# A change to a kernel

A Trainium2 kernel in Tile. Each change is traced through the code before it is run; then its result is given, and at the end why.

## The inputs

From the reference program:

~~~python
D_MODEL = 1024
BATCH = 1
SEQ = 256
DEPTH = 2
N_HEADS = 16
HEAD_DIM = 64
ATTN_DIM = N_HEADS * HEAD_DIM
ROT_DIM = HEAD_DIM // 4
ROPE_THETA = 500000.0
D_FF = 2816
FFN_RESIDUAL_WEIGHT = 0.5
N_A_LAYERS = DEPTH // 2
N_B_LAYERS = DEPTH - N_A_LAYERS
DILATION_PAIRS = ((128, 1), (512, 4), (2048, 16))
MOBA_BLOCK = 256
MOBA_TOPK = 3
MOBA_Q_CHUNK = 32
RMS_EPS = 1e-6
kernel_name = 'hybrid_dilated_moba_yoco'
_drawn_inputs = setup_inputs
def setup_inputs(seed: int = 0) -> dict:
    key = jax.random.key(seed)
    ks = jax.random.split(key, 18)
    f32 = jnp.float32
    def w(k, shape, fan_in):
        return jax.random.normal(k, shape, f32) * (fan_in ** -0.5)
    def gain(k, shape):
        return 1.0 + 0.02 * jax.random.normal(k, shape, f32)
    return {
        'x': jax.random.normal(ks[0], (BATCH, SEQ, D_MODEL), f32),
        'ffn1_norm': gain(ks[1], (DEPTH, D_MODEL)),
        'ffn1_w_gate': w(ks[2], (DEPTH, D_MODEL, D_FF), D_MODEL),
        'ffn1_w_up': w(ks[3], (DEPTH, D_MODEL, D_FF), D_MODEL),
        'ffn1_w_down': w(ks[4], (DEPTH, D_FF, D_MODEL), D_FF),
        'mix_norm': gain(ks[5], (DEPTH, D_MODEL)),
        'ffn2_norm': gain(ks[6], (DEPTH, D_MODEL)),
        'ffn2_w_gate': w(ks[7], (DEPTH, D_MODEL, D_FF), D_MODEL),
        'ffn2_w_up': w(ks[8], (DEPTH, D_MODEL, D_FF), D_MODEL),
        'ffn2_w_down': w(ks[9], (DEPTH, D_FF, D_MODEL), D_FF),
        'a_w_qkv': w(ks[10], (N_A_LAYERS, D_MODEL, 3 * ATTN_DIM), D_MODEL),
        'a_w_o': w(ks[11], (N_A_LAYERS, ATTN_DIM, D_MODEL), ATTN_DIM),
        'kv_norm': gain(ks[12], (D_MODEL,)),
        'kv_w': w(ks[13], (D_MODEL, 2 * ATTN_DIM), D_MODEL),
        'b_w_q': w(ks[14], (N_B_LAYERS, D_MODEL, ATTN_DIM), D_MODEL),
        'b_w_o': w(ks[15], (N_B_LAYERS, ATTN_DIM, D_MODEL), ATTN_DIM),
        'final_norm': gain(ks[16], (D_MODEL,)),
    }
def setup_inputs(seed=0):
    import zlib
    import numpy as np
    out = dict(_drawn_inputs(seed))
    spreads = {}
    factors = {'ffn1_norm': 4.464,
     'mix_norm': 6.527,
     'ffn2_norm': 5.076,
     'kv_norm': 8.0,
     'final_norm': 2.859}
    for name, (base, spread) in spreads.items():
        noise = np.random.default_rng([zlib.crc32(name.encode()), seed]).standard_normal(out[name].shape)
        drawn = base * np.exp(spread * noise) if base else spread * noise
        out[name] = __import__('jax').numpy.asarray(drawn.astype(out[name].dtype))
    for name, factor in factors.items():
        out[name] = (out[name] * factor).astype(out[name].dtype)
    return out
~~~

## The kernel

This version passes the check below. Parts that the changes do not touch are left out, as marked.

~~~python
from contextlib import ExitStack
import numpy as np
import concourse.bass as bass
import concourse.tile as tile
from concourse import mybir
from concourse.masks import make_identity
from concourse._compat import with_exitstack
F32 = mybir.dt.float32
F32R = mybir.dt.float32r
AF = mybir.ActivationFunctionType
ALU = mybir.AluOpType
P = 128
S = 256
NT = S // P
D = 1024
KD = D // P
F = 2816
KF = F // P
H = 16
DH = 64
HG = 4
NG = H // HG
ROT = 16
HALF = ROT // 2
Q = 32
LEAD = 4
EPS = 1e-6
SCALE = DH ** -0.5
BIG = 1e30
GAINS = [("ffn1_norm", 0), ("mix_norm", 0), ("ffn2_norm", 0), ("kv_norm", None),
         ("ffn1_norm", 1), ("mix_norm", 1), ("ffn2_norm", 1)]
LAST_O = ("o", H // 2 - 1)
GX = len(GAINS) * KD
HOMES = ("mk", "gf", "qk", "qk", "pT", "kx6", "kx4", "kx2", "kx0")
# ... lines 35 to 56 left out
def trunk(ctx: ExitStack, tc: tile.TileContext, a: dict, out: bass.AP):
    nc = tc.nc
    PS = bass.MemoryType.PSUM
    const = ctx.enter_context(tc.tile_pool(name="const", bufs=1))
    rawp = ctx.enter_context(tc.tile_pool(name="rawp", bufs=5))
    wp = ctx.enter_context(tc.tile_pool(name="wp", bufs=7))
    xp = ctx.enter_context(tc.tile_pool(name="xp", bufs=1))
    ap_ = ctx.enter_context(tc.tile_pool(name="ap", bufs=22))
    ep = ctx.enter_context(tc.tile_pool(name="ep", bufs=5))
    pp = ctx.enter_context(tc.tile_pool(name="pp", bufs=2))
    sp = ctx.enter_context(tc.tile_pool(name="sp", bufs=4))
    accp = ctx.enter_context(tc.tile_pool(name="accp", bufs=5, space=PS))
    trp = ctx.enter_context(tc.tile_pool(name="trp", bufs=3, space=PS))
    aside = ctx.enter_context(tc.tile_pool(name="aside", bufs=1, space=bass.MemoryType.DRAM))
    def atile(shape, dt=F32, name="a"):
        return ap_.tile(shape, dt, tag="a", name=name)
    def acc(name):
        return accp.tile([P, 512], F32, tag="acc", name=name)
    def flat(ap):
        return ap.rearrange("p c n -> p (c n)")
    def parts_of(hi, lo, src, scale=1.0, later=None):
        def rest():
            if isinstance(scale, float):
                return first, nc.vector.tensor_sub(lo, src, hi.bitcast(F32))
            return first, nc.vector.scalar_tensor_tensor(lo, src, scale, hi.bitcast(F32), op0=ALU.mult, op1=ALU.subtract)
        first = nc.scalar.activation(hi, src, AF.Copy, scale=scale)
        (later or (lambda call: call()))(rest)
    def etile(name, dt=F32):
        return ep.tile([P, S], dt, tag="e", name=name)
    def trt(name):
        return trp.tile([P, 512], F32, tag="tr", name=name)
    both = const.tile([P, GX + KD * S], F32, name="gains_hT")
    gT, hT = both[:, :GX], both[:, GX:].rearrange("p (k s) -> p k s", s=S)
    def load_x(engine, k, end):
        cols = slice(GX + k * S if k else 0, GX + end * S)
        engine.dma_start(both[:, cols], a["gains_xT"][:, cols])
    early = rawp.tile([P, 2, 2, 512], F32, tag="raw", name="raw_0")
# ... lines 94 to 101 left out
    mean = const.tile([P, 1], F32, name="mean")
    nc.vector.memset(mean, 1.0 / D)
    expo = const.tile([P, 1], F32, name="expo")
    nc.vector.memset(expo, -0.5)
    def table(func, after):
        scrap = sp.tile([P, 1], F32, tag="scrap", name="scrap")
        nc.scalar.activation(scrap, after, func, scale=0.0)
    table(AF.Silu, expo)
    ident = const.tile([P, P], F32, name="ident")
    make_identity(nc, ident)
    blocks_mean = const.tile([P, P], F32, name="blocks_mean")
    same = const.tile([P, Q], F32, name="same")
# ... lines 114 to 119 left out
    rot = const.tile([P, NT, 2, ROT], F32, name="rot")
    def load_mask(i):
        mask = xp.tile([P, 3 * P], F32, tag="mk", name=f"mask_{i}")
        nc.sync.dma_start(mask, a["masks"][i])
        return mask
    marks, loads = {}, []
    def queued(p):
        stack = ExitStack()
        for ins in marks.get(p, ()):
            stack.enter_context(tc.issue_after(ins.ins))
        return stack
    def unit(name, k, n, srcs, behind=()):
        raw = rawp.tile([P, k, n], F32, tag="raw", name=f"raw_{name}")
# ... lines 133 to 136 left out
        for j in range(0, k, 1024 // n):
            kk = min(1024 // n, k - j)
            wh = wp.tile([P, kk, n], F32R, tag="wh", name=f"wh_{name}_{j}")
            wl = wp.tile([P, kk, n], F32R, tag="wl", name=f"wl_{name}_{j}")
# ... lines 141 to 147 left out
    def rows(w, k0, k, c0, n):
        return w[k0 * P:(k0 + k) * P, c0:c0 + n].rearrange("(k p) n -> p k n", p=P)
    def product(accs, xh, xl, ws, first, last):
        for ac, (wh, wl) in zip(accs, ws):
            nc.tensor.matmul(ac, xh, wh, start=first, stop=False)
        for ac, (wh, wl) in zip(accs, ws):
            nc.tensor.matmul(ac, xh, wl, start=False, stop=False)
        for ac, (wh, wl) in zip(accs, ws):
            nc.tensor.matmul(ac, xl, wh, start=False, stop=last)
    def products_t(acs, wss, xs, first, last, between=None):
        for ac, ws in zip(acs, wss):
            for i, ((wh, wl), x) in enumerate(zip(ws, xs)):
                nc.tensor.matmul(ac, wh, flat(x), start=first and i == 0, stop=False)
            if between is not None:
                between()
                between = None
        for ac, ws in zip(acs, wss):
            for i, ((wh, wl), x) in enumerate(zip(ws, xs)):
                nc.tensor.matmul(ac[:, :S], wl, x[:, 0, :], start=False, stop=last and i == len(ws) - 1)
    twos = {}
    def gain(k, gi, name, tag="x"):
        if tag == "x":
            if k % 2 == 0:
                twos[name] = xp.tile([P, 2, 2, S], F32R, tag=f"xx{k // 2}", name=f"x_{name}_{k}")
            x = twos[name][:, k % 2]
        else:
            x = xp.tile([P, 2, S], F32R, tag=f"{tag}{k}", name=f"x_{name}_{k}")
        g = gT[:, gi * KD + k:gi * KD + k + 1]
        parts_of(x[:, 0, :], x[:, 1, :], hT[:, k, :], g)
        return x
    def by_token(xs):
        return [lambda k, t=t: tuple(xs[k][:, i, t * P:(t + 1) * P] for i in range(2)) for t in range(NT)]
    class Norm:
        def __init__(self, gi, name):
            self.gi, self.name, self.x, self.late, self.col, self.row = gi, name, [], [], None, None
        def block(self, k):
            self.scale(k)
            self.square(k)
        def scale(self, k):
            self.x.append(gain(k, self.gi, self.name))
        def square(self, k):
            if k % 2:
                self.two_squares(k - 1)
        def two_squares(self, k):
            sq = atile([P, 2, S], name=f"sq_{self.name}_{k}")
            nc.scalar.activation(sq, hT[:, k:k + 2, :], AF.Square)
            if k:
                nc.vector.tensor_add(self.two, self.two, sq)
            else:
                self.two = sq
            if k == KD - 2:
                self.ss = sp.tile([P, S], F32, tag="ss", name=f"ss_{self.name}", bufs=1)
                nc.vector.tensor_add(self.ss, self.two[:, 0], self.two[:, 1])
        def finish(self):
            ps = trt(f"col_{self.name}")
            for t in range(NT):
                nc.tensor.matmul(ps[:, t:t + 1], self.ss[:, t * P:(t + 1) * P], mean, start=True, stop=True)
            v = sp.tile([P, NT], F32, tag="var", name=f"v_{self.name}")
            marks[self.name] = [nc.vector.tensor_scalar_add(v, ps[:, :NT], EPS)]
            r = sp.tile([P, NT], F32, tag="rms", name=f"c_{self.name}")
            nc.gpsimd.tensor_tensor(r, v, expo.to_broadcast([P, NT]), op=ALU.pow)
            self.col = [r[:, t:t + 1] for t in range(NT)]
        def fold(self):
            turned = etile(f"t_{self.name}")
            nc.vector.transpose(turned, self.ss)
            self.part = sp.tile([P, S // Q], F32, tag="part", name=f"part_{self.name}")
            nc.vector.tensor_reduce(self.part, turned.rearrange("p (c j) -> p c j", j=Q), axis=mybir.AxisListType.X,
                                    op=ALU.add)
        def gather(self):
            ps = trt(f"row_{self.name}")[:, :S // Q]
            nc.tensor.matmul(ps, blocks_mean, self.part, start=True, stop=True)
            v = sp.tile([P, S // Q], F32, tag="vars", name=f"w_{self.name}")
            marks[self.name] = [nc.vector.tensor_scalar_add(v, ps, EPS)]
            self.root = sp.tile([P, S // Q], F32, tag="root", name=f"d_{self.name}")
            nc.gpsimd.tensor_tensor(self.root, v, expo.to_broadcast([P, S // Q]), op=ALU.pow)
        def total(self):
            def small(n):
                return sp.tile([P, S // Q], F32, tag="small", name=f"{n}_{self.name}", bufs=6)
            half, pair, quarter, all_, self.var = [small(n) for n in ("half", "pair", "quarter", "all", "w")]
            for to, of in ((0, 1), (1, 0)):
                nc.scalar.activation(half[to * DH:(to + 1) * DH], self.part[of * DH:(of + 1) * DH], AF.Copy)
            nc.vector.tensor_add(pair, self.part, half)
            for to in range(P // Q):
                of = to ^ 1
                nc.scalar.activation(quarter[to * Q:(to + 1) * Q], pair[of * Q:(of + 1) * Q], AF.Copy)
            nc.vector.tensor_add(all_, pair, quarter)
            marks[self.name] = [nc.vector.tensor_scalar(self.var, all_, 1.0 / D, EPS, op0=ALU.mult, op1=ALU.add)]
        def rooted(self):
            self.root = sp.tile([P, S // Q], F32, tag="root", name=f"d_{self.name}")
            nc.gpsimd.tensor_tensor(self.root, self.var, expo.to_broadcast([P, S // Q]), op=ALU.pow)
        def columns(self):
            r = sp.tile([P, NT], F32, tag="rms", name=f"c_{self.name}")
            for b in range(P // Q):
                own = slice(b * Q, (b + 1) * Q)
                nc.gpsimd.tensor_copy(r[own], self.root[own, b::P // Q])
            self.col = [r[:, t:t + 1] for t in range(NT)]
        def no_product(self):
            self.fold()
            self.total()
            self.rooted()
            self.columns()
        def halved(self):
            half = sp.tile([P, NT], F32, tag="half", name=f"h_{self.name}")
            for t in range(NT):
                nc.gpsimd.tensor_scalar(half[:, t:t + 1], self.col[t], 0.5, None, op0=ALU.mult)
            return [half[:, t:t + 1] for t in range(NT)]
        def spread(self):
            self.row = sp.tile([P, S], F32, tag="row", name=f"r_{self.name}", bufs=1)
            nc.vector.transpose(self.row.rearrange("p (c j) -> p c j", j=Q),
                                self.root.rearrange("p (c o) -> p c o", o=1).to_broadcast([P, S // Q, Q]))
        def xs(self):
            return by_token(self.x)
    class Agenda:
        def __init__(self):
            self.now, self.calls = 0.0, []
        def after(self, wait, call, *args):
            self.calls.append((self.now + wait, call, args))
            self.calls.sort(key=lambda c: c[0])
        def soon(self, call):
            self.after(0.7, call)
        def run_next(self):
            at, call, args = self.calls.pop(0)
            self.now = max(self.now, at)
            call(*args)
        def run(self, steps):
            for cost in steps:
                if cost is None:
                    self.run_next()
                    continue
                self.now += cost
                while self.calls and self.calls[0][0] <= self.now:
                    self.run_next()
    class Pieces:
        def __init__(self, specs, beside):
            self.specs, self.raws, self.parts, self.rest, self.behind = specs, [], [], [], None
            self.beside = list(beside)
        def load(self, u):
            while len(self.raws) <= min(u, len(self.specs) - 1):
                name, k, n, srcs = self.specs[len(self.raws)]
                raw = rawp.tile([P, k, n], F32, tag="raw", name=f"raw_{name}")
                for dst, src in srcs:
                    loads.append(nc.sync.dma_start(raw if dst is None else raw[:, :, dst], src))
                self.raws.append(raw)
                for call in self.beside[len(self.raws) - 1:len(self.raws)]:
                    call()
        def split(self, i):
            end = 2 * len(self.specs)
            while len(self.parts) <= min(i, end - 1):
                m = len(self.parts)
                u, j = divmod(m, 2)
                self.load(u + 2)
                name, k, n, _ = self.specs[u]
                k //= 2
                raw = self.raws[u][:, j * k:j * k + k]
                wh, wl = [wp.tile([P, k, n], F32R, tag=tag, name=f"{tag}_{name}_{j}") for tag in ("wh", "wl")]
                nc.scalar.activation(wh, raw, AF.Copy)
                self.parts.append([(wh[:, r, :], wl[:, r, :]) for r in range(k)])
                self.rest.append(lambda wl=wl, raw=raw, wh=wh: nc.vector.tensor_sub(wl, raw, wh.bitcast(F32)))
                with queued(self.behind):
                    while len(self.rest) > (m < end - 1):
                        self.rest.pop(0)()
        def __getitem__(self, i):
            return self.get(i)
        def get(self, i, lead=LEAD):
            self.split(i + lead)
            return self.parts[i]
    def joined(ac, name, s=None):
        s = etile(f"j_{name}") if s is None else s
        nc.scalar.activation(s, ac[:, S:], AF.Copy)
        nc.vector.tensor_add(s, ac[:, :S], s)
        return s
    def quarter_sums(x, hi, lo, name):
        q = atile([P, 4, P], name=f"q_{name}")
        x = x.rearrange("p a (t n) -> p (a t) n", n=P)
        nc.vector.tensor_sub(q[:, :2], x[:, 0::3], x[:, 1:2].to_broadcast([P, 2, P]))
        nc.vector.tensor_add(q[:, 2], q[:, 1], x[:, 0])
        nc.vector.tensor_sub(q[:, 3], x[:, 2], q[:, 2])
        rest = []
        parts_of(hi, lo, flat(q), later=rest.append)
        return rest
    def ffn_blocks(name, wg, wu, norm, first=None, beside=(), sums=None, queue=()):
        blocks, pairs, rest = [], {}, []
        def weights(f, n):
            j = 2 * f + 2 * (n == "u")
            return unit(f"{name}_{n}{f}", KD, S, [(None, rows(wu if n == "u" else wg, 0, KD, f * P, S))], queue[j:j + 2])
        def both(f, pair):
            acs = [acc(f"{name}_{n}{f}") for n in "gu"]
            cols = slice(f % 2 * P, (f % 2 + 1) * P)
            products_t(acs, [[(wh[:, cols], wl[:, cols]) for wh, wl in w] for w in pair], norm.x, True, True)
            return acs
        def four(f, pair):
            acs = [(trt if n == "u" and (i or f % 4) else acc)(f"{name}_{n}{f + i}") for n in "gu" for i in range(2)]
            cols = [slice(i * P, (i + 1) * P) for i in range(2)]
            products_t(acs, [[(wh[:, c], wl[:, c]) for wh, wl in w] for w in pair for c in cols], norm.x, True, True)
            return acs
        def close(f, gate, up, g=None, u=None):
            g = joined(gate, f"{name}_g{f}") if g is None else g
            nc.vector.tensor_mul(g, g, norm.row)
            nc.scalar.activation(g, g, AF.Silu)
            u = joined(up, f"{name}_u{f}") if u is None else u
            pair = f // 2
            if sums is not None and pair in sums:
                if f % 2 == 0:
                    pairs[pair] = atile([P, 2, S], name=f"act2_{name}_{f}")
                prod = pairs[pair][:, f % 2]
            else:
                prod = g
            nc.vector.tensor_mul(prod, g, u)
            x = atile([P, 2, S], F32R, name=f"act_{name}_{f}")
            parts_of(x[:, 0], x[:, 1], prod)
            while rest:
                rest.pop(0)()
            if prod is not g and f % 2:
                rest.extend(quarter_sums(pairs.pop(pair), *sums[pair], f"{name}_{f}"))
            blocks.append(x)
            latest.append(x)
        done = []
        def close_all():
            if done and norm.row is None:
                norm.spread()
                if norm.col is None:
                    norm.columns()
            for i, (f, *args) in enumerate(done[2:], 2):
                if len(args) == 2:
                    done[i] = early_joined(f, args)
            for args in done[:2]:
                close(*args)
            del done[:2]
        def early_joined(f, acs):
            return (f, *acs, *[joined(ac, f"{name}_{n}{f}", atile([P, 2, S], name=f"j_{name}_{n}{f}")[:, 0])
                               for n, ac in zip("gu", acs)])
        def opening():
            acs = [[(trt if 2 * i + j < 3 else acc)(f"{name}_{n}{i}") for j, n in enumerate("gu")] for i in range(4)]
            parts = []
            def split(raw, k, cols=slice(0, 512), by=2):
                wh, wl = parts[k]
                for i in range(0, 2, by):
                    nc.scalar.activation(wh[:, i:i + by, cols], raw[:, i:i + by, cols], AF.Copy)
                nc.vector.tensor_sub(wl[:, :, cols], raw[:, :, cols], wh[:, :, cols].bitcast(F32))
            def step(fs, *ks):
                sums = [(i, n) for i in fs for n in range(2)]
                wss = [[(wh[:, n, i * P:(i + 1) * P], wl[:, n, i * P:(i + 1) * P]) for wh, wl in parts[ks[0]:ks[-1] + 1]]
                       for i, n in sums]
                products_t([acs[i][n] for i, n in sums], wss, norm.x[ks[0]:ks[-1] + 1], ks[0] == 0, ks[-1] == KD - 1,
                           norm.gather if fs[0] == 3 else None)
            for k in range(KD):
                if k % 2 == 0:
                    raws = rawp.tile([P, 2, 2, 512], F32, tag="raw", name=f"raw_{k}") if k else early
                raw = raws[:, k % 2]
                parts.append([wp.tile([P, 2, 512], F32R, tag=tag, name=f"{tag}_0_{k}") for tag in ("wh", "wl")])
# ... lines 398 to 451 left out
    def left_sums(pairs, homes):
        sums, halves = {}, []
        assert len(pairs) <= len(homes)
        for i, home in zip(pairs, homes):
            if home in ("mk", "gf"):
                parts = xp.tile([P, 2, 512], F32R, tag=home, name=f"left_{i}")
                sums[i] = (parts[:, 0], parts[:, 1])
            elif home == "qk":
                if not halves:
                    both = ap_.tile([P, 2, 2, 512], F32R, tag=home, name=f"left_{i}", bufs=2)
                    halves += [both[:, 0], both[:, 1]]
                parts = halves.pop(0)
                sums[i] = (parts[:, 0], parts[:, 1])
            elif home == "pT":
                sums[i] = tuple(pp.tile([P, 512], F32R, tag=home, name=f"left_{i}_{j}") for j in range(2))
            else:
                sums[i] = tuple(xp.tile([P, 512], F32R, tag=f"{home[:2]}{int(home[2]) + j}", name=f"left_{i}_{j}")
                                for j in range(2))
        return sums
    latest = []
    class RightSums:
        def __init__(self, name, w, groups):
            self.kept, self.copies, self.moves = {}, [], []
            rows_of = w.rearrange("(i k p) (c n) -> k c p i n", k=2, p=P, n=512)
            for pairs in groups:
                m, step = len(pairs), max(pairs[-1] - pairs[0], 1)
                home = aside.tile([P, m, 4, 512], F32, tag=f"right_{name}{pairs[0]}", name=f"right_{name}{pairs[0]}")
                s00, s01, s10, s11 = [rows_of[k, c][:, pairs[0]:pairs[-1] + 1:step] for k in range(2) for c in range(2)]
                a, c, d, b = [home[:, :, j] for j in range(4)]
                self.copies += [(a, s00), (c, s11), (b, s11), (d, s10)]
                self.moves += [(a, s01), (c, s01), (b, a), (d, b)]
                self.kept.update({i: home[:, j] for j, i in enumerate(pairs)})
        def copy(self):
            if self.copies:
                with tc.issue_after(loads[-1].ins):
                    nc.sync.dma_start(*self.copies.pop(0))
        def add(self):
            if self.moves:
                to, of = self.moves.pop(0)
                nc.gpsimd.dma_start(to, of, accum_op=ALU.add)
        def paced(self):
            scrap = sp.tile([P, 1], F32, tag="scrap", name="scrap")
            mark = nc.gpsimd.tensor_copy(scrap, latest[-1][:, 0, 0:1].bitcast(F32))
            with tc.issue_after(mark.ins):
                self.add()
    class MadeSums:
        def __init__(self, name, w, pairs):
            home = aside.tile([P, len(pairs), 4, 512], F32, tag=f"made_{name}", name=f"made_{name}")
            self.w, self.name, self.todo, self.ready = w, name, list(enumerate(pairs)), []
            self.home, self.kept = home, {i: home[:, j] for j, i in enumerate(pairs)}
        def load(self):
            j, i = self.todo.pop(0)
            parts = [atile([P, 512], name=f"made_{self.name}{i}_{n}") for n in range(4)]
            with tc.issue_after(loads[-1].ins):
                for n, part in enumerate(parts):
                    k, c = divmod(n, 2)
                    nc.sync.dma_start(part, self.w[(2 * i + k) * P:(2 * i + k + 1) * P, c * 512:(c + 1) * 512])
            self.ready.append((j, parts))
        def make(self):
            j, (b11, b12, b21, b22) = self.ready.pop(0)
            nc.vector.tensor_add(b11, b11, b12)
            nc.vector.tensor_add(b12, b22, b12)
            nc.vector.tensor_add(b22, b11, b22)
            nc.vector.tensor_add(b21, b22, b21)
            for n, part in enumerate((b11, b12, b21, b22)):
                nc.gpsimd.dma_start(self.home[:, j, n], part)
    def made(sums, loads_at, makes_at):
        calls = {}
        for at in loads_at:
            calls.setdefault(at, []).append(sums.load)
        for at in makes_at:
            calls.setdefault(at, []).insert(0, sums.make)
        return {at: lambda run=run: [call() for call in run] for at, run in calls.items()}
    def spaced(copies, adds):
        calls = {}
        for at, sums in copies:
            calls.setdefault(at, []).append(sums.copy)
        for at, sums in adds:
            calls.setdefault(at, []).append(sums.paced)
        return {at: lambda run=run: [call() for call in run] for at, run in calls.items()}
    def together(*tables):
        calls = [dict(enumerate(t)) if not isinstance(t, dict) else t for t in tables]
        def run(f):
            for t in calls:
                if f in t:
                    t[f]()
        return [lambda f=f: run(f) for f in range(KF // 2)]
    def ffn(name, layer, which, norm, after, first=None, beside=(), homes=HOMES, fast=(), queue=(), kept={}, calls={}):
        wg, wu, wd = (a[f"ffn{which}_w_{n}"][layer] for n in ("gate", "up", "down"))
        sums = left_sums(fast, homes)
        blocks = ffn_blocks(name, wg, wu, norm, first, together(beside, calls), sums, queue)
        if which == 1:
            table(AF.Exp, blocks[-1][:, 0, 0:1].bitcast(F32))
        down(f"{name}_d", wd, blocks, sums, kept, norm.halved(), after)
    def quartered(name, w, acts, sums, kept, collected, tail=2):
        blocks = [[tuple(x[:, i, t * P:(t + 1) * P] for i in range(2)) for x in acts] for t in range(NT)]
        c11, c12, m1, m5, m7 = [acc(f"dn_{name}_{n}") for n in ("11", "12", "m1", "m5", "m7")]
        c21, m6, c22 = [trt(f"dn_{name}_{n}") for n in ("21", "m6", "22")]
        begun = set()
        def add(n, ac, x, ws, last=False):
            product([ac], *x, [ws], n not in begun, last)
            begun.add(n)
        def split(n, src):
            k = src.shape[1]
            wh, wl = [wp.tile([P, k, 512], F32R, tag=tag, name=f"{tag}_{name}_{n}") for tag in ("wh", "wl")]
            nc.scalar.activation(wh, src, AF.Copy)
            nc.vector.tensor_sub(wl, src, wh.bitcast(F32))
            return [(wh[:, i, :], wl[:, i, :]) for i in range(k)]
        def load(i):
            raw = rawp.tile([P, 4, 512], F32, tag="raw", name=f"raw_{name}_{i}")
            if i in kept:
                nc.sync.dma_start(raw[:, :2], rows(w, 2 * i, 2, 0, 512))
                nc.sync.dma_start(raw[:, 2], w[(2 * i + 1) * P:(2 * i + 2) * P, 512:])
                right = rawp.tile([P, 4, 512], F32, tag="raw", name=f"raw_{name}_{i}r")
                nc.sync.dma_start(right, kept[i])
                b11, b21 = split(f"{i}a", raw[:, :2])
                b22, = split(f"{i}b", raw[:, 2:3])
                ta, tc = split(f"{i}c", right[:, :2])
                td, tb = split(f"{i}d", right[:, 2:])
                return b11, b21, b22, ta, tc, tb, td
            nc.sync.dma_start(raw.rearrange("p (k c) n -> p k (c n)", k=2), rows(w, 2 * i, 2, 0, D))
            if i not in sums:
                return split(f"{i}a", raw[:, :2]) + split(f"{i}b", raw[:, 2:])
            n = 2 * (sorted(set(sums) - set(kept)).index(i) % 2)
            ac, bd = [xp.tile([P, 2, 512], F32, tag=f"xx{n + j}", name=f"sum_{name}_{i}{('ac', 'bd')[j]}") for j in range(2)]
            nc.vector.tensor_add(ac, raw[:, 0::3], raw[:, 1:2].to_broadcast([P, 2, 512]))
            nc.vector.tensor_add(bd[:, 0], ac[:, 0], raw[:, 3])
            nc.vector.tensor_add(bd[:, 1], bd[:, 0], raw[:, 2])
            b11, b21 = split(f"{i}a", raw[:, 0::2])
            b22, = split(f"{i}b", raw[:, 3:])
            ta, tc = split(f"{i}c", ac)
            tb, td = split(f"{i}d", bd)
            return b11, b21, b22, ta, tc, tb, td
        def fast(i, ws):
            b11, b21, b22, ta, tc, tb, td = ws
            l7, l5, l6, l3 = [tuple(v[:, j * P:(j + 1) * P] for v in sums[i]) for j in range(4)]
            x = [[blocks[t][2 * i + k] for k in range(2)] for t in range(NT)]
            last = i == max(sums)
            for n, ac, left, right in (("1", m1, x[0][0], b11), ("11", c11, x[0][1], b21), ("12", c12, l3, b22),
                                       ("5", m5, l5, ta), ("7", m7, l7, tc), ("6", m6, l6, tb),
                                       ("21", c21, x[1][1], td)):
                add(n, ac, left, right, last and len(n) == 1)
        def collect():
            a, b, c, d = [atile([P, 512], name=f"co_{name}_{n}") for n in "abcd"]
            nc.scalar.activation(a, m1, AF.Copy)
            nc.vector.tensor_sub(b, m6, a)
            nc.vector.tensor_sub(c, m7, b)
            nc.vector.tensor_sub(b, b, m5)
            nc.vector.scalar_tensor_tensor(d, m5, -1.0, c, op0=ALU.mult, op1=ALU.subtract)
            return [[a, b], [c, d]]
        quarters = [[("11", c11), ("12", c12)], [("21", c21), ("22", c22)]]
        pairs = KF // 2
        ahead, held = [load(0)], []
        for i in range(pairs):
# ... lines 606 to 608 left out
            if i in sums:
                fast(i, ws)
                if i == max(sums):
                    collected(collect())
            elif i < pairs - tail:
                for k in range(2):
                    for t in range(NT):
                        for c in range(2):
                            add(*quarters[t][c], blocks[t][2 * i + k], ws[2 * k + c])
            else:
                held += [(2 * i + k, ws[2 * k:2 * k + 2]) for k in range(2)]
        def close(t, c, cols=slice(0, 512), ac=None, between=None):
            n = quarters[t][c][0] if ac is None else "end"
            whole = quarters[t][c][1] if ac is None else ac
            to = whole[:, :cols.stop - cols.start]
            for j, (k, ws) in enumerate(held):
                add(n, to, blocks[t][k], tuple(v[:, cols] for v in ws[c]), k == KF - 1)
                if between is not None and j == len(held) - 2:
                    between()
            return whole
        return close
    def down(name, w, acts, sums, kept, cols, norm):
        outs = []
        def collected(shared):
            for t in range(NT):
                for part in shared[t]:
                    nc.scalar.activation(part, part, AF.Copy, scale=cols[t])
            outs.extend(shared)
        close = quartered(name, w, acts, sums, kept, collected)
        def turn(c, half):
            tr = trt(f"dt_{name}_{c}_{half}")
            for i in range(2):
                for t in range(NT):
                    at = i * S + t * P
                    nc.tensor.transpose(tr[:, at:at + P], outs[t][c][:, (2 * half + i) * P:(2 * half + i + 1) * P], ident)
            d = 4 * c + 2 * half
            h = hT[:, d:d + 2, :]
            nc.vector.tensor_add(h, tr.rearrange("p (k s) -> p k s", s=S), h)
            for i in range(2):
                norm.block(d + i)
        def turn_first():
            for half in range(2):
                turn(0, half)
        for c in range(2):
            for t in range(NT):
                ac = close(t, c, between=turn_first if (t, c) == (0, 1) else None)
                nc.vector.scalar_tensor_tensor(outs[t][c], ac, cols[t], outs[t][c], op0=ALU.mult, op1=ALU.add)
        norm.late += [lambda half=half: turn(1, half) for half in range(2)]
    def down_last(name, w, acts, sums, kept, h, cols, part, after):
        def collected(shared):
            for t in range(NT):
                for c in range(2):
                    nc.vector.scalar_tensor_tensor(h[t][c], shared[t][c], cols[t], h[t][c], op0=ALU.mult, op1=ALU.add)
        close = quartered(name, w, acts, sums, kept, collected)
        for t in range(NT):
            for c in range(2):
                n = 512 if (t, c) != (1, 1) else S
                ac = close(t, c, slice(0, n))
                nc.vector.scalar_tensor_tensor(h[t][c], ac, cols[t], h[t][c], op0=ALU.mult, op1=ALU.add)
                part(t, slice(c * 512, c * 512 + n))
            if t:
                end = close(1, 1, slice(S, 512), acc(f"dn_{name}_end")[:, :S])
                hc = h[1][1][:, S:]
                nc.vector.scalar_tensor_tensor(hc, end, cols[t], hc, op0=ALU.mult, op1=ALU.add)
                part(t, slice(512 + S, 1024), True)
            after(t)
    def out_t(name, pieces, base, blocks, norm, queue, tail=3):
        accs = [acc(f"ot_{name}_{i}") for i in range(KD // 2)]
        def step(i, k, ws):
            wh, wl = ws
            for j in range(2):
                d = slice((2 * i + j) * P, (2 * i + j + 1) * P)
                ac = accs[i][:, j * S:(j + 1) * S]
                hi, lo = blocks[k][:, 0, :], blocks[k][:, 1, :]
                nc.tensor.matmul(ac, wh[:, d], hi, start=k == 0 and j == 0, stop=False)
                nc.tensor.matmul(ac, wh[:, d], lo, start=False, stop=False)
                nc.tensor.matmul(ac, wl[:, d], hi, start=False, stop=k == KD - 1 and j == 1)
        for k in range(KD - tail):
            with queued(queue.get(k)):
                ws = pieces.get(base + k, 3)[0]
            while len(blocks) <= k:
                yield None
            for i in range(KD // 2):
                step(i, k, ws)
                yield 0.72
        held = [(k, pieces[base + k][0]) for k in range(KD - tail, KD)]
        while len(blocks) < KD:
            yield None
        for i in range(KD // 2):
# ... lines 698 to 705 left out
    def rotate(v, t, name):
        n = v.shape[1]
        cs = rot[:, t, 0:1, :].to_broadcast([P, n, ROT])
        sn = rot[:, t, 1:2, :].to_broadcast([P, n, ROT])
        ta = sp.tile([P, n, ROT], F32, tag="rota", name=f"ra_{name}", bufs=2)
        tb = sp.tile([P, n, ROT], F32, tag="rotb", name=f"rb_{name}", bufs=2)
        nc.vector.tensor_mul(ta, v[:, :, :ROT], cs)
        nc.vector.tensor_mul(tb[:, :, :HALF], v[:, :, HALF:ROT], sn[:, :, :HALF])
        nc.vector.tensor_mul(tb[:, :, HALF:], v[:, :, :HALF], sn[:, :, HALF:])
        nc.vector.tensor_add(v[:, :, :ROT], ta, tb)
    def attention(agenda, operands, mask, name, blocks, idle):
# ... lines 717 to 719 left out
        def scores(pairs):
            qk, _ = operands(pairs[0] // (HG // 2))
            heads = [(p, i) for p in pairs for i in range(2)]
            ps = [(acc if n > 2 else trt)(f"s_{name}{p}_{i}") for n, (p, i) in enumerate(heads)]
            for n, (q, k) in enumerate(((0, 0), (0, 1), (1, 0))):
                for to, (p, i) in zip(ps, heads):
                    b, own = p % (HG // 2), owns[i]
                    nc.tensor.matmul(to[:, segs[1]], qk[own, q, b, 1], qk[own, k, 2 + b].rearrange("p t n -> p (t n)"),
                                     start=n == 0, stop=n == 2)
            for to, (p, i) in zip(ps, heads):
# ... lines 730 to 735 left out
            for n, (to, (p, i)) in enumerate(zip(ps, heads)):
                nm = sp.tile([P, NT], F32, tag="nm", name=f"nm_{name}{p}_{i}", bufs=8)
                ls = sp.tile([P, NT], F32, tag="ls", name=f"ls_{name}{p}_{i}", bufs=8)
# ... lines 739 to 747 left out
        def soften(sm, nm, ls):
            for t, seg in enumerate(segs):
                nc.scalar.activation(sm[:, seg], sm[:, seg], AF.Exp, bias=nm[:, t:t + 1], scale=-1.0,
                                     accum_out=ls[:, t:t + 1])
            agenda.after(1.3, scale, sm, ls)
        def scale(sm, ls):
            nc.vector.reciprocal(ls, ls)
            for t, seg in enumerate(segs):
                done = nc.gpsimd.tensor_scalar(sm[:, seg], sm[:, seg], ls[:, t:t + 1], None, op0=ALU.mult)
            scaled.append(done)
            with tc.issue_after(done.ins):
                for call in idle.get(len(scaled), ()):
                    call()
        def turned(p, i, n):
            if n == 0:
                trs[p, i] = trt(f"pt_{name}{p}_{i}")
            nc.tensor.transpose(trs[p, i][:, n * P:(n + 1) * P], sms[p, i][:, n * P:(n + 1) * P], ident)
        def turn(p, i, begun=0):
            for n in range(begun, 3):
                turned(p, i, n)
            tr = trs[p, i][:, :3 * P]
            pT = pTs[p, i] = pp.tile([P, 2, 3 * P], F32R, tag="pT", name=f"pT_{name}{p}_{i}")
            hi = nc.scalar.activation(pT[:, 0], tr, AF.Copy)
            def rest():
                marks[p] = [hi, nc.vector.tensor_sub(pT[:, 1], tr, pT[:, 0].bitcast(F32))]
            agenda.soon(rest)
# ... lines 774 to 799 left out
        def values_on(p):
            values(p, True)
        def close(p, s, acs):
            for own, ac in zip(owns, acs):
                nc.vector.tensor_add(s[own], ac[:DH], s[own])
            x = atile([P, 2, S], F32R, name=f"oT_{name}{p}")
            def split():
                parts_of(x[:, 0], x[:, 1], s, later=lambda low: agenda.soon(lambda: marks.update({("o", p): low()})))
            agenda.soon(split)
            agenda.after(1.5, arrived, x)
        def arrived(x):
            blocks.append(x)
            if len(blocks) == KD:
                table(AF.Silu, x[:, 0, 0:1].bitcast(F32))
        return scores, turn, values, values_on
    def mixer(name, segs, plan, wo, mask, after, queue={}, beside=(), idle={}):
        n = HG * DH
        blocks, heads, qks, vss = [], {}, {}, {}
# ... lines 818 to 829 left out
        def column(norm):
            if norm is segs[0][0]:
                norm.finish()
            else:
                norm.no_product()
            pieces.behind = norm.name
# ... lines 836 to 840 left out
        scores, turn, values, values_on = attention(agenda, lambda g: (qks[g], vss.get(g)), mask, name, blocks, idle)
        def turns(p):
            for i in range(2):
                turn(p, i)
        def turn_in(g, t):
            if t == 0:
                qks[g] = ap_.tile([P, 2, 4, NT, P], F32R, tag="qk", name=f"qk_{name}{g}", bufs=2)
# ... lines 848 to 854 left out
            if t == NT - 1:
                for wait, step, p in plan[g]:
                    agenda.after(wait, {"s": scores, "t": turns, "v": values, "vt": values_on}[step], p)
        def evacuate(i, t, r, ac, parts):
            at, turned = 0, []
# ... lines 860 to 864 left out
            for kind, _, _, c, first in parts:
                for j in range(c // n):
# ... lines 867 to 874 left out
                    at += n
            for g in sorted(set(turned)):
                if ("q", g, t) in heads and ("k", g, t) in heads:
                    agenda.after(4.4 - 0.8 * t if i == 0 else 3.2, turn_in, g, t)
        def projections():
            for i, (norm, x, parts) in enumerate(segs):
                acs = [acc(f"{''.join(part[0] for part in parts)}_{name}{i}_{t}") for t in range(NT)]
                for k0 in range(0, KD, 4):
                    for t in range(NT):
# ... lines 884 to 887 left out
                        if k0 + 4 == KD:
                            agenda.after(0.6 if norm.col is None else 0.0,
                                         lambda t=t, i=i, norm=norm, ac=acs[t], parts=parts:
                                         evacuate(i, t, norm.col[t], ac, parts))
        agenda.run(projections())
        agenda.run(out_t(f"{name}o", pieces, base, blocks, after, queue))
    def first(k):
        if k % 2 == 0:
            load_x(nc.sync, k, k + 2 if k else 1)
        n0.scale(k)
    n0, n1, n2 = Norm(0, "n0"), Norm(1, "n1"), Norm(2, "n2")
    n3, n5, n6 = Norm(4, "n3"), Norm(5, "n5"), Norm(6, "n6")
    f10, f20, f11, f21 = [RightSums(name, w, groups) for name, w, groups in (
        ("f10_d", a["ffn1_w_down"][0], ((1, 3), (5, 7))),
        ("f20_d", a["ffn2_w_down"][0], ((2, 4), (6, 8))),
        ("f11_d", a["ffn1_w_down"][1], ((1, 3), (5, 7))),
        ("f21_d", a["ffn2_w_down"][1], ((1, 2), (4, 5), (7, 8))))]
    calls_f10 = spaced([(at, f10) for at in (2, 2, 3, 3, 4, 4, 5, 5)], [(at, f10) for at in (3, 4, 5, 6, 7, 8, 9, 9)])
    ffn("f10", 0, 1, n0, n1, first, fast=(1, 2, 3, 4, 5, 6, 7), kept=f10.kept, calls=calls_f10)
    nc.sync.dma_start(rot, a["rot"].rearrange("t p c n -> p t c n"))
    mask = load_mask(0)
    xs = n1.xs()
    w, n = a["a_w_qkv"][0], HG * DH
    qk = [(n1, xs, [("q", w, g * n, n, g), ("k", w, H * DH + g * n, n, g)]) for g in range(NG)]
    v = [(n1, xs, [("v", w, 2 * H * DH + g * n, 2 * n, g)]) for g in (0, 2)]
    def steps(g, first, *at):
        return [(first, "s", (2 * g, 2 * g + 1))] + [(wait, step, 2 * g + i)
                                                     for wait, step, i in zip(at, "tvtv", (0, 0, 1, 1))]
    def joined_steps(g, first, *at):
        return [(first, "s", (2 * g, 2 * g + 1))] + [(wait, step, 2 * g + i)
                                                     for wait, step, i in zip(at, ("t", "vt", "v"), (0, 0, 1))]
    def ending(at, apart=2.6):
        return [(at, "t", 4)] + [(at + apart * i + 2.1, "vt" if i < 3 else "v", 4 + i) for i in range(4)]
    mixer("a", [qk[0], v[0], qk[1], qk[2], qk[3], v[1]],
          [steps(0, 3.0, 11.0, 14.5, 16.5, 19.3), steps(1, 3.0, 11.0, 13.8, 16.5, 19.3), steps(2, 3.0),
           [(4.0, "s", (6, 7))] + ending(8.4)],
          a["a_w_o"][0], mask, n2, {3: 4, 4: 5}, beside=[lambda: None] * 2 + [f20.copy] * 12, idle={4: [f20.add] * 2, 8: [f20.add], 12: [f20.add], 16: [f20.add] * 3})
    calls_f20 = spaced([(at, f11) for at in range(4, 8)], [(1, f20)] + [(at, f11) for at in range(6, 10)])
    m20 = MadeSums("f20_d", a["ffn2_w_down"][0], (0, 3, 7))
    ffn("f20", 0, 2, n2, n3, fast=tuple(range(9)), queue=(6, 7) + (LAST_O,) * 6, kept=m20.kept | f20.kept,
        calls=calls_f20, beside=together(made(m20, (0, 1, 2), (1, 2, 3))))
    kx = []
    calls_f11 = spaced([(at, f11) for at in range(1, 5)], [(at, f11) for at in range(2, 10, 2)])
    ffn("f11", 1, 1, n3, n5, homes=HOMES[:5]+("qk","qk"), fast=(1, 2, 3, 4, 5, 6, 7),
        beside=[lambda k=k: kx.append(gain(k, 3, "kx", "kx")) for k in range(KD)], kept=f11.kept, calls=calls_f11)
    mask = load_mask(1)
    xkv, xq = by_token(kx), n5.xs()
    wq, wkv = a["b_w_q"][0], a["kv_w"]
    kv = [(n3, xkv, [("k", wkv, g * n, n, g), ("v", wkv, H * DH + g * n, n, g)]) for g in range(2)]
    q = [(n5, xq, [("q", wq, g * n, 2 * n, g)]) for g in (0, 2)]
    k2, v2 = [(n3, xkv, [(kind, wkv, c0 + 2 * n, 2 * n, 2)]) for kind, c0 in (("k", 0), ("v", H * DH))]
    mixer("b", [kv[0], q[0], kv[1], k2, q[1], v2],
          [joined_steps(0, 3.0, 11.0, 15.5, 19.8), joined_steps(1, 4.0, 12.4, 16.5, 20.7), [],
           steps(2, 2.2) + [(7.0, "s", (6, 7))] + ending(9.4, 2.7)],
          a["b_w_o"][0], mask, n6, {3: 4}, beside=[lambda: None] * 2 + [f21.copy] * 12, idle={4: [f21.add], 8: [f21.add] * 2, 16: [f21.add] * 3})
    gfin = xp.tile([P, D], F32, tag="gf", name="gfin")
    nc.sync.dma_start(gfin, a["final_norm"].rearrange("(o d) -> o d", o=1).to_broadcast([P, D]))
    calls_f21 = spaced([], [(at, f21) for at in range(1, 7)])
    sums = left_sums((1, 2, 3, 4, 5, 6, 7, 8), ("mk", "kx4", "kx6", "qk", "qk", "pT","qk","qk"))
    h = [[xp.tile([P, 512], F32, tag=f"kx{2 * t + c}", name=f"h_{t}_{c}") for c in range(2)] for t in range(NT)]
    def turn_h(t, c):
        tr = trt(f"h_{t}_{c}")
        for k in range(4):
            nc.tensor.transpose(tr[:, k * P:(k + 1) * P], hT[:, 4 * c + k, t * P:(t + 1) * P], ident)
        nc.scalar.activation(h[t][c], tr, AF.Copy)
    turns = [lambda t=t, c=c: turn_h(t, c) for t in range(NT) for c in range(2)]
    blocks = ffn_blocks("f21", a["ffn2_w_gate"][1], a["ffn2_w_up"][1], n6, beside=together([lambda: None] + turns, calls_f21), sums=sums,
                        queue=(4, 5, 6, 7) + (LAST_O,) * 4)
    parts = [[], []]
    outs = [[None, None] for t in range(NT)]
    def finish_part(t, cols, last=False):
        n = cols.stop - cols.start
        part = sp.tile([P, 1], F32, tag="ssqf", name=f"ssq_{t}_{cols.start}", bufs=5)
        junk = atile([P, 512], name=f"sq_{t}_{cols.start}")[:, :n]
        c, o = divmod(cols.start, 512)
        src = h[t][c][:, o:o + n]
        if last:
            nc.vector.tensor_tensor_reduce(junk, src, src, scale=1.0 / D, scalar=total(t), op0=ALU.mult, op1=ALU.add,
                                           accum_out=part)
            parts[t] = [part]
# ... lines 968 to 970 left out
        if o == 0:
            outs[t][c] = atile([P, 512], name=f"out_{t}_{c}")
        nc.vector.tensor_mul(outs[t][c][:, o:o + n], src, gfin[:, cols])
    def total(t):
        v = sp.tile([P, 1], F32, tag="varf", name=f"var_{t}")
        nc.gpsimd.tensor_scalar(v, parts[t][0], parts[t][1], EPS, op0=ALU.add, op1=ALU.add)
        for part in parts[t][2:]:
            nc.gpsimd.tensor_tensor(v, v, part, op=ALU.add)
        return v
    def finish(t):
        v = total(t) if len(parts[t]) > 1 else parts[t][0]
        r = sp.tile([P, 1], F32, tag="rmsf", name=f"rms_{t}")
        nc.gpsimd.tensor_tensor(r, v, expo, op=ALU.pow)
        if t == 0:
            for c in range(2):
                nc.scalar.activation(outs[t][c], outs[t][c], AF.Copy, scale=r)
                nc.sync.dma_start(out[0, :P, c * 512:(c + 1) * 512], outs[t][c])
            return
        first, own, rest, left = outs[t][1][:, :S], outs[t][0][:, :384], outs[t][1][:, S:], outs[t][0][:, 384:]
        nc.scalar.activation(own, own, AF.Copy, scale=r)
        for part in (first, left, rest):
            nc.vector.tensor_scalar_mul(part, part, r)
        for engine, part, c0 in ((nc.sync, first, 512), (nc.scalar, outs[t][0], 0), (nc.sync, rest, 512 + S)):
            engine.dma_start(out[0, t * P:(t + 1) * P, c0:c0 + part.shape[-1]], part)
    down_last("f21_d", a["ffn2_w_down"][1], blocks, sums, f21.kept, h, n6.halved(), finish_part, finish)
_INS = ["ffn1_w_gate", "ffn1_w_up", "ffn1_w_down", "ffn2_w_gate", "ffn2_w_up", "ffn2_w_down",
        "a_w_qkv", "a_w_o", "kv_w", "b_w_q", "b_w_o", "final_norm"]
def kernel(**inputs):
    import concourse.bacc as bacc
    from concourse.bass_utils import run_bass_kernel_spmd
    nc = bacc.Bacc("TRN2", target_bir_lowering=False, num_devices=1, dynamic_dma_scratch_size=1024)
    rot, masks = shape_constants()
    x = np.asarray(inputs["x"])[0]
    xT = x.T.reshape(KD, P, S).transpose(1, 0, 2)
    rows = [np.asarray(inputs[n] if layer is None else inputs[n][layer]) for n, layer in GAINS]
    gains = np.concatenate([g.reshape(KD, P) for g in rows]).T
    gains_xT = np.concatenate([gains, xT.reshape(P, KD * S)], axis=1)
    arrays, args = {}, {}
    for name, v in [(n, inputs[n]) for n in _INS] + [("gains_xT", gains_xT), ("rot", rot), ("masks", masks)]:
        v = np.ascontiguousarray(v)
        arrays[f"in_{name}_dram"] = v
        args[name] = nc.dram_tensor(f"in_{name}_dram", v.shape, mybir.dt.from_np(v.dtype), kind="ExternalInput").ap()
    out = nc.dram_tensor("out_0_dram", (1, S, D), F32, kind="ExternalOutput").ap()
    with tile.TileContext(nc) as tc:
        trunk(tc, args, out)
    r = run_bass_kernel_spmd(nc, [arrays], core_ids=[0])
    return r.results[0]["out_0_dram"]
~~~

## The check

Each version is built for the chip and then run in the instruction-level simulator with its race detector on. The run must end, and the outputs must be finite and agree with the reference within bounds. A version can fail by a data race, a semaphore race, a deadlock, NaN or inf, wrong values, a read of memory that it has not written, or a refusal by the build. The simulator fills memory that was never written with NaN and refuses most reads of bytes that still belong to an earlier tile. Tile gives a tile its slot at its first write; tiles of one tag take their slots in the order in which the code first writes them, while other ready work may be reordered; a deadlock over slots is found when the kernel is built.

## Change 1, to the kernel above

~~~diff
--- before.py
+++ after.py
@@ -572,7 +572,7 @@
             nc.sync.dma_start(raw.rearrange("p (k c) n -> p k (c n)", k=2), rows(w, 2 * i, 2, 0, D))
             if i not in sums:
                 return split(f"{i}a", raw[:, :2]) + split(f"{i}b", raw[:, 2:])
-            n = 2 * (sorted(set(sums) - set(kept)).index(i) % 2)
+            n = 2 * (sorted(set(sums) - set(kept)).index(i) % 2 if name != "f21_d" else 0)
             ac, bd = [xp.tile([P, 2, 512], F32, tag=f"xx{n + j}", name=f"sum_{name}_{i}{('ac', 'bd')[j]}") for j in range(2)]
             nc.vector.tensor_add(ac, raw[:, 0::3], raw[:, 1:2].to_broadcast([P, 2, 512]))
             nc.vector.tensor_add(bd[:, 0], ac[:, 0], raw[:, 3])
@@ -923,9 +923,7 @@
            [(4.0, "s", (6, 7))] + ending(8.4)],
           a["a_w_o"][0], mask, n2, {3: 4, 4: 5}, beside=[lambda: None] * 2 + [f20.copy] * 12, idle={4: [f20.add] * 2, 8: [f20.add], 12: [f20.add], 16: [f20.add] * 3})
     calls_f20 = spaced([(at, f11) for at in range(4, 8)], [(1, f20)] + [(at, f11) for at in range(6, 10)])
-    m20 = MadeSums("f20_d", a["ffn2_w_down"][0], (0, 3, 7))
-    ffn("f20", 0, 2, n2, n3, fast=tuple(range(9)), queue=(6, 7) + (LAST_O,) * 6, kept=m20.kept | f20.kept,
-        calls=calls_f20, beside=together(made(m20, (0, 1, 2), (1, 2, 3))))
+    ffn("f20", 0, 2, n2, n3, fast=(1, 2, 3, 4, 5, 6, 7, 8), queue=(6, 7) + (LAST_O,) * 6, kept=f20.kept, calls=calls_f20)
     kx = []
     calls_f11 = spaced([(at, f11) for at in range(1, 5)], [(at, f11) for at in range(2, 10, 2)])
     ffn("f11", 1, 1, n3, n5, homes=HOMES[:5]+("qk","qk"), fast=(1, 2, 3, 4, 5, 6, 7),
@@ -940,10 +938,9 @@
           [joined_steps(0, 3.0, 11.0, 15.5, 19.8), joined_steps(1, 4.0, 12.4, 16.5, 20.7), [],
            steps(2, 2.2) + [(7.0, "s", (6, 7))] + ending(9.4, 2.7)],
           a["b_w_o"][0], mask, n6, {3: 4}, beside=[lambda: None] * 2 + [f21.copy] * 12, idle={4: [f21.add], 8: [f21.add] * 2, 16: [f21.add] * 3})
-    gfin = xp.tile([P, D], F32, tag="gf", name="gfin")
-    nc.sync.dma_start(gfin, a["final_norm"].rearrange("(o d) -> o d", o=1).to_broadcast([P, D]))
+    m21 = MadeSums("f21_d", a["ffn2_w_down"][1], (0, 3))
     calls_f21 = spaced([], [(at, f21) for at in range(1, 7)])
-    sums = left_sums((1, 2, 3, 4, 5, 6, 7, 8), ("mk", "kx4", "kx6", "qk", "qk", "pT","qk","qk"))
+    sums = left_sums(range(9), ("mk", "kx4", "kx6", "qk", "qk", "pT", "qk", "qk", "gf"))
     h = [[xp.tile([P, 512], F32, tag=f"kx{2 * t + c}", name=f"h_{t}_{c}") for c in range(2)] for t in range(NT)]
     def turn_h(t, c):
         tr = trt(f"h_{t}_{c}")
@@ -951,7 +948,7 @@
             nc.tensor.transpose(tr[:, k * P:(k + 1) * P], hT[:, 4 * c + k, t * P:(t + 1) * P], ident)
         nc.scalar.activation(h[t][c], tr, AF.Copy)
     turns = [lambda t=t, c=c: turn_h(t, c) for t in range(NT) for c in range(2)]
-    blocks = ffn_blocks("f21", a["ffn2_w_gate"][1], a["ffn2_w_up"][1], n6, beside=together([lambda: None] + turns, calls_f21), sums=sums,
+    blocks = ffn_blocks("f21", a["ffn2_w_gate"][1], a["ffn2_w_up"][1], n6, beside=together([lambda: None] + turns, calls_f21, made(m21, (0, 1), (1, 2))), sums=sums,
                         queue=(4, 5, 6, 7) + (LAST_O,) * 4)
     parts = [[], []]
     outs = [[None, None] for t in range(NT)]
@@ -992,7 +989,9 @@
             nc.vector.tensor_scalar_mul(part, part, r)
         for engine, part, c0 in ((nc.sync, first, 512), (nc.scalar, outs[t][0], 0), (nc.sync, rest, 512 + S)):
             engine.dma_start(out[0, t * P:(t + 1) * P, c0:c0 + part.shape[-1]], part)
-    down_last("f21_d", a["ffn2_w_down"][1], blocks, sums, f21.kept, h, n6.halved(), finish_part, finish)
+    gfin = xp.tile([P, D], F32, tag="xx2", name="gfin")
+    nc.sync.dma_start(gfin, a["final_norm"].rearrange("(o d) -> o d", o=1).to_broadcast([P, D]))
+    down_last("f21_d", a["ffn2_w_down"][1], blocks, sums, m21.kept | f21.kept, h, n6.halved(), finish_part, finish)
 _INS = ["ffn1_w_gate", "ffn1_w_up", "ffn1_w_down", "ffn2_w_gate", "ffn2_w_up", "ffn2_w_down",
         "a_w_qkv", "a_w_o", "kv_w", "b_w_q", "b_w_o", "final_norm"]
 def kernel(**inputs):
~~~

### Trace

1. The diff, hunk by hunk.
   - `quartered.load`: `n` becomes 0 for `f21_d`, so its `ac`/`bd` tiles use tags `xx0`, `xx1` only.
   - f20 call: `m20` is dropped; `fast` goes from 0..8 to 1..8; `kept=f20.kept`, and `beside` is gone.
   - Before f21's blocks: the `gfin` tile on tag `gf` and its DMA are removed; `m21 = MadeSums(..., (0, 3))` is added, with a DRAM home [128, 2, 4, 512].
   - `left_sums` for f21: pairs 0..8 replace 1..8, with a ninth home `gf`.
   - f21 `beside`: `made(m21, (0, 1), (1, 2))` joins, using four tag-`a` tiles per load.
   - End: `gfin` is made on tag `xx2` and loaded before `down_last`, whose `kept` is now `m21.kept | f21.kept`.

2. The index `n`. For f21, sums = {0..8} and kept = {0, 3} plus {1, 2, 4, 5, 7, 8}, so only pair 6 is left: index 0, `n` = 0, tags `xx0` and `xx1`. For f20, sums = {1..8} and kept = {2, 4, 6, 8}; pairs 1, 3, 5, 7 take indices 0..3, so `n` runs 0, 2, 0, 2 and tags reach `xx3`. All four tags exist from `tag=f"xx{k // 2}"`, and both shapes are 4 KiB per partition ([P,2,2,256] and [P,2,512] in 4-byte elements). Within f20, pair 5 takes `xx0` again after pair 1's `split` calls have read it. n3's `gain` tiles come with `turn_first` and later, written after every `load`. This closes.

3. f20 without `m20`. Is every pair served? KF // 2 = 11. Pair 0 is not in sums and 0 < 11 - 2, so the `elif` adds it to all four quarters at full 512 columns. Pairs 1..8 go through `fast`, and `max(sums)` = 8 calls `collect`. Pairs 9 and 10 are held. `down` closes each quarter with the default `cols=slice(0, 512)`. Homes from HOMES: 1 mk, 2 gf, 3 and 4 qk, 5 pT, 6 kx6, 7 kx4, 8 kx2. The `kx` tiles of f11 are written only later. Removing `beside` is harmless: `together((), calls)` yields 11 callables. f20 closes.

4. `m21`. At f = 0, `load` takes pair 0's four [P,512] tiles. At f = 1, `insert(0, sums.make)` makes pair 0 before pair 3 is loaded. At f = 2, pair 3 is made. `makes_at` never finds `ready` empty. Does the order stored match `kept` as read? `load` reads `right[:, :2]` as ta, tc and `right[:, 2:]` as td, tb. `make` stores b11+b12, b22-input+b12, their totals: a = b11+b12, c = b12+b22, d = a+b22+b21, b = a+b22. The loop order `(b11, b12, b21, b22)` gives a, c, d, b. That agrees.

5. Slots of tag `a` (22). At f = 0..2 there are at most two `made` groups of four, a few `act` tiles, `act2` and `q`. The largest crowd comes later: after pair 8 there are 18 acts plus `act2` and `q`, 20 in all, and pairs 9 and 10 are outside sums, so they need only acts. `collect` runs after pair 8's products, when the earlier acts have had their last reads. No cycle shows here.

6. f21's left homes: 0 mk, 1 kx4, 2 kx6, 3 and 4 one qk tile, 5 pT, 6 and 7 a second qk tile (`bufs=2`), 8 gf. `assert len(pairs) <= len(homes)` holds, 9 and 9. `mk` last held mixer b's mask, whose reads precede f21. `gf` last held a f11 left sum, [P,2,512], 4 KiB, and `gfin` no longer competes for it. `h` uses kx0..kx3, apart from kx4..kx7. No overlap.

7. `gfin` on `xx2`. The tag's last holder is n6's x for k = 4, 5, read by the matmuls inside `ffn_blocks`. The new DMA is written after that call, so it waits for those reads and nothing before it needs `gfin`. The first reader is `nc.vector.tensor_mul(outs[t][c][:, o:o + n], src, gfin[:, cols])`, inside `finish_part`, run from `down_last`. `finish_part` finds `gfin` as a closure variable, bound by then. Pair 6's sums stay on `xx0`/`xx1` because of the first hunk, so they do not need `gfin`'s slot. This closes.

8. Products of f21 with pair 0 now fast. Which accumulators does `fast` touch? The list names "1", "11", "12", "5", "7", "6", "21". The name "22" is absent. Before the change, pair 0 went through the `elif` and wrote `c22` across 512 columns, with start set by `n not in begun`. Now pairs 0..8 are all in sums, so the `elif` is never entered: i = 9 and 10 fail `i < pairs - tail` and go to `held`. Lines 606 to 608 are left out; they stand where `ws` is obtained, and `ws` is all the printed lines take from them.

9. What then writes `c22` in f21? Only `close`. In `down_last`, `n = 512 if (t, c) != (1, 1) else S`, so for (1, 1) the call is `close(1, 1, slice(0, 256))`. There `to = whole[:, :cols.stop - cols.start]` is `c22[:, :256]`, and the four held blocks write 256 columns, the first with start set. The Trainium skill's PSUM page says that a first matmul clears written-bits over its bank but not data, so the other columns stay as they were.

10. What reads it? `close` returns `whole`, not `to`: `return whole`. Then `nc.vector.scalar_tensor_tensor(h[t][c], ac, cols[t], h[t][c], ...)` takes `ac` = all 512 columns of `c22` into `h[1][1]`. Columns 256..511 have not been written in this tile. Is there a later or earlier writer? The second call `close(1, 1, slice(S, 512), acc(f"dn_{name}_end")[:, :S])` targets a different bank, under the name "end". In the old code the full-width read was right, because `c22[:, 256:]` carried pair 0's products while `end` carried the held ones. f20 with `range(9)` was also right, since `down` closes 512 wide. So neither passing use covers this combination.

11. What do those bytes hold? `c22` is a `trt` tile in one of three slots of tag `tr`, which earlier transposes and `ffn_blocks` up-sums used. The read therefore meets another tile's data, or unwritten PSUM. It occurs on every schedule, since no printed line writes those columns. If the read were let through, stale values would enter `h[1][1][:, 256:]` and the output.

12. Weighing. Slots, homes, the `made` order and `gfin` close. The certain fault is the full-width read of `c22` after a half-width write, near the end of f21. The build has no slot cycle on the printed lines, so the forecast is that the simulator refuses this read before any output comparison.

Verdict before the run: it reads memory that it has not written, or goes out of bounds (chance of passing: 4 in 100).

### Result

The version read memory that it had not written, or went out of bounds.

~~~text
RuntimeError: Attempt to read data for psum tensor dn_f21_d_22_10051 (id: 355) accessed memory that's potentially conflicting with
  - f21_u19_9806 (line 87, id: 343)
~~~

## Trying a fix

Steps 9 and 10 found this fault. The tensor read, `dn_f21_d_22_10051` (id 355), is `c22`; the conflicting `f21_u19_9806` (id 343, line 87, likely in `trt`) is an earlier up-sum. The read after `close(t, c, slice(0, n))` must cover only `n` columns; `down` reads nothing unwritten.

~~~diff
--- before.py
+++ after.py
@@ -665,5 +665,6 @@
                 n = 512 if (t, c) != (1, 1) else S
                 ac = close(t, c, slice(0, n))
-                nc.vector.scalar_tensor_tensor(h[t][c], ac, cols[t], h[t][c], op0=ALU.mult, op1=ALU.add)
+                hn = h[t][c][:, :n]
+                nc.vector.scalar_tensor_tensor(hn, ac[:, :n], cols[t], hn, op0=ALU.mult, op1=ALU.add)
                 part(t, slice(c * 512, c * 512 + n))
             if t:
~~~

For (1, 1) the read now covers `c22[:, :256]`, which the held products write; columns 256 to 511 of `h[1][1]` keep the collected sums and get `end` once. The other three closes still cover 512 columns. No tile or slot is added. What remains is a fault that this read hid: the output comparison with pair 0 now fast, or the late load of `gfin` on `xx2`. Both look sound in the code, so passing is likely. Chance of passing: 91 in 100.

The patched version passed the check.

The run confirms the predicted pass: `h[1][1][:, 256:]` now takes only the shared sums and `end`, and the outputs agree within bounds. The patched version was not run on a chip. The patch cures the fault, adds no order and gives up no part of the change. The check ran the whole, so no hunk, such as `gfin` on `xx2`, is proven alone. The printed code shows no other place to mend.

## Why change 1 failed

The deciding rule is the check's own: the simulator refuses most reads of bytes that still belong to an earlier tile, and it refused this one. In the passing kernel pair 0 took the `elif` and wrote `c22` 512 columns wide, which made the full-width read right.

A chip would be harmed (not run). Old up-sum products, whose second half comes from `flat(x)`, would be scaled and added into `h[1][1]`, from which the output is made.

The trace in hindsight. The verdict before the run was right, by the true cause, and steps 8 to 10 decide it. Step 11 left the old owner open among "earlier transposes and `ffn_blocks` up-sums"; the message settles it as an up-sum.

Step 5 is false in "The largest crowd comes later: after pair 8 ... 20 in all". After pairs 9 and 10 all 22 acts are alive for `down_last`, which fills the 22 slots. Its finding of no cycle is borne out, since the patched version built and passed. Step 5 also leaned on `ffn_blocks` lines that are left out.

Step 7 is false in "because of the first hunk". As step 2 found, pair 6 is the only pair in f21's `sums` that is not kept, so its index is 0 and the old expression gives `n` = 0 as well; the first hunk changes nothing here.

To carry over. When a change moves a block from the plain path to a fast path that skips an accumulator, list the accumulator's remaining writers with their column ranges and compare them with the width that is read, above all where a helper writes a slice and returns the whole tile.
